# A change to a kernel

A Trainium2 kernel in raw Bass. Each change is traced through the code before it is run; then its result is given, and at the end why.

## The inputs

From the reference program:

~~~python
D_MODEL = 1024
BATCH = 1
SEQ = 512
DEPTH = 2
GRID_W = 64
CTX_LEN = 256
N_MIXERS = 2
N_ATT = (DEPTH + 1) // 2
N_RWKV = DEPTH // 2
HEAD_DIM = 64
ATT_Q_HEADS = D_MODEL // HEAD_DIM
ATT_KV_HEADS = ATT_Q_HEADS // 4
ATT_GROUP = ATT_Q_HEADS // ATT_KV_HEADS
WINDOW = 128
BLOCK = 128
ROPE_BASE = 10000.0
RWKV_HEADS = D_MODEL // HEAD_DIM
DECAY_LORA = 64
ICLR_LORA = 64
GATE_LORA = 128
D_FF = 4 * D_MODEL
NORM_EPS = 1e-6
GN_EPS = 64e-5
NEG_INF = -1e30
F32 = jnp.float32
PLE_DIM = 256
N_EVEN = (DEPTH + 1) // 2
N_ODD = DEPTH // 2
DA_HEADS = 4
DA_HEAD_DIM = 64
DA_V_DIM = 2 * DA_HEAD_DIM
DA_QK_WIDTH = DA_HEADS * 2 * DA_HEAD_DIM
DA_WIDTH = DA_HEADS * DA_V_DIM
HG_HEADS = 4
HG_KDIM = 128
HG_VDIM = 128
HG_KWIDTH = HG_HEADS * HG_KDIM
HG_WIDTH = HG_HEADS * HG_VDIM
HG_CHUNK = 64
DL_HEADS = 16
DL_HEAD_DIM = D_MODEL // DL_HEADS
DL_PAIRS = ((128, 1), (512, 4), (2048, 16))
FFN_DIM = 4 * D_MODEL
ROPE_THETA = 500000.0
ROT_DIM = 64 // 4
ALPHA = (2 * DEPTH) ** 0.25
def setup_inputs(seed=0):
    out = dict(first_inputs(seed))
    for name, value in second_inputs(seed + 1).items():
        if name != "x":
            out[name + "_2"] = value
    return out
def setup_inputs(seed=0):
    import zlib
    import numpy as np
    out = dict(_drawn_inputs(seed))
    spreads = {}
    factors = {'ada_b': 2.792,
     'att_q_gain': 8.0,
     'att_k_gain': 8.0,
     'att_sink': 8.0,
     'rwkv_w1': 5.484,
     'rwkv_w2': 5.829,
     'rwkv_gn_g': 3.213,
     'rwkv_gn_b': 46.947,
     'da_lambda_2': 5.601,
     'da_subln_g_2': 64.0,
     'hg_lb_logits_2': 26.859,
     'hg_norm_g_2': 64.0,
     'ple_norm_g_2': 4.297,
     'ln1_g_2': 4.101,
     'ln1_b_2': 4.279,
     'ln2_g_2': 4.182,
     'ln2_b_2': 4.528}
    for name, (base, spread) in spreads.items():
        noise = np.random.default_rng([zlib.crc32(name.encode()), seed]).standard_normal(out[name].shape)
        drawn = base * np.exp(spread * noise) if base else spread * noise
        out[name] = jnp.asarray(drawn.astype(out[name].dtype))
    for name, factor in factors.items():
        out[name] = (out[name] * factor).astype(out[name].dtype)
    return out
~~~

## The kernel

This version passes the check below. Parts that the changes do not touch are left out, as marked.

~~~python
# ... lines 1 to 4 stand in the diff
P = 128
F32 = mybir.dt.float32
F32R = mybir.dt.float32r
ALU = mybir.AluOpType
ACT = mybir.ActivationFunctionType
AX = mybir.AxisListType
MUL, ADD, SUB, MAX, MIN = ALU.mult, ALU.add, ALU.subtract, ALU.max, ALU.min
T = 512
TC = 256
TT = T + TC
CH = 64
RING = 3
# ... lines 17 to 22 left out
def _vec_layout():
    at = 0
    for name, n in [("adab0", 48), ("adab1", 48), ("n10", 8), ("n11", 8), ("n20", 8), ("n21", 8),
                    ("qg", 1), ("kg", 1), ("sink", 16), ("mu", 48), ("w0", 16), ("a0", 8), ("kk", 8),
                    ("ka", 8), ("rk", 8), ("gng", 8), ("gnb", 8), ("c", 16),
                    ("ln1g0", 8), ("ln1b0", 8), ("ln2g0", 8), ("ln2b0", 8), ("plg0", 8),
                    ("ln1g1", 8), ("ln1b1", 8), ("ln2g1", 8), ("ln2b1", 8), ("plg1", 8),
                    ("subg", 1), ("hgg", 1), ("lb", 8), ("lam", 4), ("e6", 1), ("e5", 1), ("egn", 1),
# ... lines 31 to 34 left out
NVEC = _vec_layout()
class Sig:
# ... lines 37 to 39 left out
    def up(self, *key, by=1):
        self.n += by
        assert not self.final or self.value[key] == self.n, (self.name, key)
        self.value[key] = self.n
        return self.sem, by
    def at(self, *key):
        assert not self.final or key in self.value, (self.name, key)
        return self.sem, self.value.get(key, 1)
    def all(self):
        return self.sem, max(self.value.values(), default=1)
# ... lines 50 to 93 left out
PANELS = _panels()
PIDX = {key: n for n, (key, _, _) in enumerate(PANELS)}
# ... lines 96 to 98 left out
    for p, (_, stage, kc) in enumerate(PANELS):
# ... lines 100 to 110 left out
UNITS, PUNITS, FIRST = _units()
def program(nc, ins, out_d, scratch):
    ctx = ExitStack()
    uid = [0]
    def alloc(stack, shape, dt=F32, name="t"):
        uid[0] += 1
        return stack.enter_context(nc.sbuf_tensor(f"{name}{uid[0]}", shape, dt))
    sigs = []
    def sig(name):
        sigs.append(Sig(ctx, nc, name))
        return sigs[-1]
# ... lines 122 to 124 left out
    B = [ctx.enter_context(nc.psum_tensor(f"ps{i}", [P, 512], F32)) for i in range(8)]
    CST = alloc(ctx, [P, 5, P], name="cst")
# ... lines 127 to 130 left out
    ADA = alloc(ctx, [P, 2, 6, 8, 2], name="ada")
# ... lines 132 to 135 left out
    ID, ONES, BONES = CST[:, 0, :], CST[:, 1, :], CST[:, 2, :]
# ... lines 137 to 141 left out
    def vec(name, i=0, n=1, rows=slice(0, P)):
        a = VCOLS[name][0] + i
        return VEC[rows, a:a + n]
    MAIN, CTX = (0, T, 0), (T, TC, 1)
    BOTH = [MAIN, CTX]
    w_in = [sig(f"panel_in{i}") for i in range(RING)]
# ... lines 148 to 150 left out
    def sp_panels(e, upto):
        while sent[0] <= upto:
            p = sent[0]
            if p >= RING:
                if PANELS[p - RING][2] == 0:
                    e.wait_ge(*raw_at(p - RING))
                else:
                    e.wait_ge(*w_lo.at(PUNITS[p - RING][-1]))
            e.dma_start(RW[p % RING][:, :], ins["w"][p]).then_inc(*w_in[p % RING].up(p, by=16))
            sent[0] += 1
# ... lines 161 to 167 left out
    def act_hi(e, u):
        p, kc, m, _, held, _ = UNITS[u]
        w = RW[p % RING][:, :].rearrange("p (k n) -> p k n", k=kc)[:, :, m * P:m * P + P]
        if m == 0:
            e.wait_ge(*w_in[p % RING].at(p))
        if held is not None:
            e.wait_ge(*unit_done[PANELS[UNITS[held][0]][1]].at("unit", held))
        e.activation(unit(u)[0][:, 0:kc, :], w, ACT.Copy).then_inc(*w_hi.up(u))
    def dve_lo(e, u):
        p, kc, m, _, _, _ = UNITS[u]
        w = RW[p % RING][:, :].rearrange("p (k n) -> p k n", k=kc)[:, :, m * P:m * P + P]
        hi, lo = unit(u)
        e.wait_ge(*w_hi.at(u))
        e.tensor_tensor(lo[:, 0:kc, :], w, hi[:, 0:kc, :].bitcast(F32), SUB).then_inc(*w_lo.up(u))
    def pe_tile(e, u, out, x):
        kc = UNITS[u][1]
        hi, lo = unit(u)
# ... lines 185 to 194 left out
    SG = alloc(stS, [P, 2, T], name="sg")
# ... lines 196 to 208 left out
    def start_act(e):
# ... lines 210 to 218 left out
        e.activation(SC[:, :, :], vec("c", 0, 16).rearrange("p (k c) -> p k c", c=2), ACT.Exp,
                     scale=-1.0).then_inc(*sc_ac.up("exp"))
# ... lines 221 to 276 left out
    class Norm:
# ... lines 278 to 313 left out
        def rate(self, e, s):
            r = self.sums(s)
            e.wait_ge(*self.mm.at(s))
            e.activation(r, B[self.banks[s]][:, 0:self.segs[s][1]], ACT.Ln, scale=1.0 / 1024,
                         bias=vec("e6")).then_inc(*self.ac.up("ln", s))
            e.wait_ge(*self.ac.at("ln", s))
            e.activation(r, r, ACT.Exp, scale=-0.5).then_inc(*self.ac.up("r", s))
        def act_step(self, e, i):
            if i < len(self.steps):
# ... lines 323 to 325 left out
                e.activation(q, q, ACT.Identity, scale=MOD[:, self.layer, self.which, k, c:c + 1],
                             bias=ADA[:, self.layer, 3 * self.which, k, c:c + 1]).then_inc(*self.ac.up("mod", s, k))
# ... lines 328 to 361 left out
    SQ, QR = n0.Q[0:2], n0.Q[2:4]
# ... lines 363 to 382 left out
        o, n, _ = BOTH[s]
# ... lines 384 to 386 left out
    def hsrc(hi, lo, sg):
        return lambda k: (hi[:, k, sg[0]:sg[0] + sg[1]], lo[:, k, sg[0]:sg[0] + sg[1]])
# ... lines 389 to 432 left out
    def qkv_pe(e):
        def norm(t):
# ... lines 435 to 478 left out
    def qkv_act(e):
        def norm(t):
# ... lines 481 to 488 left out
        for t, (m, s) in enumerate(QTILES):
            n = BOTH[s][1]
            q, sq = QR[t % 2][:, 0:n], SQ[t % 2][:, 0:n]
# ... lines 492 to 531 left out
    def qkv_dve(e):
# ... lines 533 to 541 left out
        def rope(t):
            if QTILES[t][1] == 1:
                return
            q, sq, d = QR[t % 2][:, :], SQ[t % 2][:, :], qk_dst(t)
# ... lines 546 to 639 left out
    def att_act(e):
        def scores(n):
            for j, (i, i0, b0, cnt) in enumerate(ATILES[n]):
# ... lines 643 to 648 left out
                e.activation(S4[n % 3][:, i, i0 * P:(i0 + cnt) * P], B[t % 4][:, 0:cnt * P], ACT.Copy,
                             scale=0.125).then_inc(*at_ac.up("score", t))
# ... lines 651 to 763 left out
        def __init__(self, u0, mm, ac, dv, src, segs, add, tail, then, ready=None):
# ... lines 765 to 811 left out
    def gated(layer, part):
        def add(e, m, sg, b):
            d = res(m, sg)
            return e.scalar_tensor_tensor(out=d, in0=b, scalar=ADA[:, layer, part, m, sg[2]:sg[2] + 1], in1=d,
                                          op0=MUL, op1=ADD)
        return add
# ... lines 818 to 825 left out
        def __init__(self, stage, src, segs, st, HH, HL, gate, alpha, tick, norm, tail=None, then=(), bank_read=None):
# ... lines 827 to 917 left out
                    e.tensor_tensor(r, r, r, MUL).then_inc(*self.dv.up("sq", f))
# ... lines 919 to 951 left out
    n1.hi, n1.lo = HH0, HL0
# ... lines 953 to 979 left out
    FE, BON, YS = scratch["fe"], scratch["bon"], scratch["ys"]
# ... lines 981 to 994 left out
    NB = alloc(stF, [P, 24], name="nb")
# ... lines 996 to 1010 left out
    MIXES = [(1, BOTH, 1, 0), (4, BOTH, 1, 1), (5, [MAIN], 2, 2), (0, [MAIN], 8, 4), (2, BOTH, 8, 12), (3, BOTH, 8, 20)]
# ... lines 1012 to 1014 left out
        o, n, _ = sg
# ... lines 1016 to 1024 left out
    def alone(e, s):
        if s.n:
            e.wait_ge(*s.now())
    def feat_pe(e):
        after(e, mlp0.dv)
        for s, sg in enumerate(BOTH):
# ... lines 1031 to 1034 left out
        def tile(g, i, s):
            t = FT_ORDER.index((g, i, s))
            mu, segs, nu, u0 = MIXES[g]
# ... lines 1038 to 1041 left out
            hi, lo = unit(u)
# ... lines 1043 to 1082 left out
        def bonus(m):
# ... lines 1084 to 1107 left out
    def feat_act(e):
        after(e, mlp0.mm, mlp0.dv, ad_dv)
        for s, sg in enumerate(BOTH):
# ... lines 1111 to 1118 left out
        for s, sg in enumerate(BOTH):
            o, n, c = sg
            for k in range(8):
                e.wait_ge(*fn_dv.at("mul", s, k))
                e.activation(H[:, k, o:o + n], H[:, k, o:o + n], ACT.Identity, scale=MOD[:, 1, 0, k, c:c + 1],
                             bias=ADA[:, 1, 0, k, c:c + 1]).then_inc(*fn_ac.up("h", s, k))
# ... lines 1125 to 1128 left out
        def mix(g):
            mu, segs, nu, u0 = MIXES[g]
# ... lines 1131 to 1163 left out
        for i in range(8):
# ... lines 1165 to 1167 left out
            for q in range(4 * i, 4 * i + 4):
# ... lines 1169 to 1173 left out
                e.activation(TM[j][:, 0:n], B[4 + q % 2][:, 0:n], ACT.Sigmoid,
                             bias=NB[:, 8 * d + m:8 * d + m + 1]).then_inc(*ft_ac.up("dec", q))
# ... lines 1176 to 1254 left out
    def feat_dve(e):
        after(e, mlp0.mm)
        for s, sg in enumerate(BOTH):
# ... lines 1258 to 1261 left out
        for s, sg in enumerate(BOTH):
# ... lines 1263 to 1275 left out
        def mix(g):
            mu, segs, nu, u0 = MIXES[g]
# ... lines 1278 to 1339 left out
        for t in range(18):
            if 0 < t < 17:
                kfloor(t - 1)
            if t < 16:
# ... lines 1344 to 1348 left out
                e.tensor_scalar(TM[j + 1][:, 0:n], TM[j][:, 0:n], vec("kk", m), None, MUL).then_inc(*ft_dv.up("kk", t))
# ... lines 1350 to 1356 left out
        for t in range(16):
# ... lines 1358 to 1360 left out
            else:
                e.wait_ge(*ft_ac.at("evac", 5, m, s))
                e.wait_ge(*ft_ac.at("bonus", m))
# ... lines 1364 to 1371 left out
    def feat_sp(e):
        e.wait_ge(*fn_dv.at("mul", 0, 7))
        e.dma_start(XSAVE, X[:, :, :]).then_inc(*x_out.up("x", by=16))
        sp_panels(e, PIDX["r", 0])
        for i in range(8):
            sp_panels(e, min(PIDX["r", 0] + (i + 4) // 2, PIDX["kr", 0] + 1))
            e.wait_ge(*ft_ac.at("evac", 3, i, 0))
            e.dma_start(fe_dst(1, i, MAIN), BS[:, i, :].rearrange("p (c t) -> p c t", t=CH)).then_inc(*r_out.up(i, by=16))
# ... lines 1380 to 1385 left out
            for s, (o, n, _) in enumerate(BOTH):
                e.wait_ge(*ft_ac.at("at", i, s))
                e.dma_start(ATS[i, :, o:o + n], TM[8 + s][:, 0:n]).then_inc(*at_out[s].up(i, by=16))
        def rates(t):
# ... lines 1390 to 1392 left out
            if t > 2:
                e.wait_ge(*ft_dv.at("gate", t - 3))
# ... lines 1395 to 1400 left out
        for t in range(16):
            m, s = KV[t]
            n, j = BOTH[s][1], 4 * (t % 3)
            sp_panels(e, PIDX["kr", 0] + (m + 5) // 2)
# ... lines 1405 to 1407 left out
                    "p (c t) -> p c t", t=CH)).then_inc(*tm_out[j + x].up("k", t, by=16))
            if t < 13:
                rates(t + 3)
        for t in range(16):
            m, s = KV[t]
            n = BOTH[s][1]
            sp_panels(e, PIDX["vr", 0] + min(3, (m + 5) // 2))
            e.wait_ge(*ft_ac.at("evac", 5, m, s))
            e.dma_start(fe_dst(6, m, BOTH[s]), TM[t % 12][:, 0:n].rearrange(
                "p (c t) -> p c t", t=CH)).then_inc(*tm_out[t % 12].up("v", t, by=16))
            if s == 0:
                e.wait_ge(*ft_dv.at("bon", m))
# ... lines 1420 to 1437 stand in the diff
    x_room = [X[:, 2 * j:2 * j + 2, :].rearrange("p a (h n) -> p (a h) n", n=CH) for j in range(4)]
    UV = [[x_room[0], x_room[1]], [x_room[2], x_room[3]]]
    BT = [[alloc(stW, [P, 16, CH], name="bt") for _ in range(2)] for _ in range(2)]
    XA = [alloc(stW, [P, 8, CH], name="xa") for _ in range(2)]
    XT = [[alloc(stW, [P, 8, CH], name="xt") for _ in range(2)] for _ in range(2)]
    QQ = [alloc(stW, [P, 8, CH], name="qq") for _ in range(2)]
    ZZ = [alloc(stW, [P, 8, CH], name="zz") for _ in range(2)]
    SS = [alloc(stW, [P, 8, CH], name="ss") for _ in range(2)]
    YY = [alloc(stW, [P, 8, CH], name="yy") for _ in range(2)]
    IN16 = alloc(stW, [P, 16, 16], name="in16")
    RI = alloc(stW, [P, 16, 16], name="ri")
    RT = alloc(stW, [P, 16, 16], name="rt")
    TP = alloc(stW, [P, 16, 16], name="tp")
    ZERO = GX[2][:, :, :].rearrange("p h n -> p (h n)")[:, 0:1040]
    stW.close()
    sn_mm, sn_ac, sn_dv = [[sig(f"scan_{x}{d}") for d in range(2)] for x in ("mm", "act", "dve")]
    sn_po = sig("scan_pool")
# ... lines 1455 to 1460 stand in the diff
    NCH = 12
# ... lines 1462 to 1467 stand in the diff
            if new:
                yield from (("g", d, i + 2, 4) for d in range(2))
            if i >= 0:
                yield from (("z", d, i, 1) for d in range(2))
                yield from (("u", d, i, 1) for d in range(2))
                if i < NCH - 1:
                    yield from (("s", d, i, 1) for d in range(2))
                if is_main(i):
                    yield from (("y", d, i, 1) for d in range(2))
            if new:
                yield from (("bt", d, i + 2, 2) for d in range(2))
            for d in range(2):
# ... lines 1480 to 1489 left out
    SPLACE = {tile: n for n, tile in enumerate(STILES)}
    def sbank(*tile):
        return B[SPLACE[tile] % 8]
    def sbank_free(e, *tile):
        if SPLACE[tile] >= 8:
            seg, d, i, k = STILES[SPLACE[tile] - 8]
            if seg in ("bt", "v", "z", "y", "u"):
                e.wait_ge(*sn_ac[d].at(seg, i, k))
            if seg not in ("bt", "v", "z", "y"):
                e.wait_ge(*sn_dv[d].at(seg, i, k))
    def half(par):
        return slice(64 * par, 64 * par + 64)
    fl = lambda b: b[:, :].rearrange("p (a t) -> p a t", t=CH)
# ... lines 1503 to 1508 left out
    def scan_pe(e):
        scan_start(e)
        for seg, d, i, _ in SEGS:
            mm, ac, dv = sn_mm[d], sn_ac[d], sn_dv[d]
            ar, bk, G, uv, bt, xa, xt, qq = (AR[d][i % 3], BK[d], GG[d][i % 3], UV[d][i % 2], BT[d][i % 2], XA[d],
# ... lines 1514 to 1516 left out
            if seg == "g":
                n2 = 2 if is_main(i) else 1
                e.wait_ge(*dv.at("tilde", i))
# ... lines 1520 to 1576 left out
            elif seg == "z":
# ... lines 1578 to 1582 left out
                e.wait_ge(*(dv.at("state", i - 1) if i else sn_set.at("s", d)))
# ... lines 1584 to 1602 left out
            else:
# ... lines 1604 to 1606 left out
                if i == NCH - 1:
# ... lines 1608 to 1612 left out
    def chunk_done(e, d, i):
        e.wait_ge(*sn_mm[d].at("y" if is_main(i) else "s", i))
    def scan_act(e):
# ... lines 1616 to 1621 left out
        def gates(d, i):
            e.wait_ge(*sn_dv[d].at("f", i))
            if i > 0:
                e.wait_ge(*sn_dv[d].at("tilde", i - 1))
            e.activation(EP[d][:, :, :], EM[d][:, :, :], ACT.Exp, scale=-DECAY).then_inc(*sn_ac[d].up("ep", i))
            e.activation(EM[d][:, :, :], EM[d][:, :, :], ACT.Exp, scale=DECAY).then_inc(*sn_ac[d].up("em", i))
        def b2(d, i):
            e.wait_ge(*sn_dv[d].at("b", i))
            if i > 0:
                e.wait_ge(*sn_mm[d].at("bt", i - 1))
            e.activation(BK[d][:, :, 2, :], BK[d][:, :, 0, :], ACT.Copy).then_inc(*sn_ac[d].up("b2", i))
        def load(d, i):
            c, first = CHUNKS[d][i], 1 if CHUNKS[d][i] < 8 else 2
            if i > 0:
                e.wait_ge(*sn_dv[d].at("tilde", i - 1))
            if i > 1:
                e.wait_ge(*sn_mm[d].at("v", i - 2, 1))
            e.dma_start(LD[d][:, 4 * d, :, :], FE[c, :, 5 * d, :, :]).then_inc(*sn_d[d].up(i, by=16))
            e.dma_start(LD[d][:, first - d:5 - d, :, :], FE[c, :, first:5, :, :]).then_inc(*sn_ld[d].up(i, by=16))
            e.dma_start(VV[d][i % 2][:, :, :], FE[c, :, 6, :, :]).then_inc(*sn_v[d][i % 2].up(i, by=16))
        def z(d, i):
            e.wait_ge(*sn_mm[d].at("z", i))
            if i > 0:
                e.wait_ge(*sn_mm[d].at("u", i - 1))
            e.activation(ZZ[d][:, :, :], fl(sbank("z", d, i, 0)), ACT.Copy).then_inc(*sn_ac[d].up("z", i, 0))
        def u(d, i):
            e.wait_ge(*sn_mm[d].at("u", i))
            e.activation(UV[d][i % 2][half(0), 0:16:2, :], fl(sbank("u", d, i, 0))[half(0), :, :], ACT.Copy).then_inc(
# ... lines 1650 to 1655 stand in the diff
        def bt(d, i):
            e.wait_ge(*sn_mm[d].at("bt", i))
            for par in range(2):
                e.activation(BT[d][i % 2][:, par:16:2, :], fl(sbank("bt", d, i, par)), ACT.Copy).then_inc(
                    *sn_ac[d].up("bt", i, par))
        def v(d, i):
            for hf in range(2):
                src = sbank("v", d, i, hf)[0:64, :].rearrange("p (j a c) -> p j a c", j=4, a=2)
                e.wait_ge(*sn_mm[d].at("v", i, hf))
                e.activation(UV[d][i % 2][0:64, 8 * hf + 1:8 * hf + 8:2, :], src[:, :, 1, :], ACT.Copy).then_inc(
                    *sn_ac[d].up("vo", i, hf))
                e.activation(UV[d][i % 2][64:128, 8 * hf:8 * hf + 8:2, :], src[:, :, 0, :], ACT.Copy).then_inc(
                    *sn_ac[d].up("v", i, hf))
        for i in range(-3, NCH):
            new, next_ = 0 <= i + 2 < NCH, i + 3 < NCH
# ... lines 1671 to 1682 left out
            for d in range(2):
                if is_main(i):
# ... lines 1685 to 1688 left out
            if next_:
                b2(0, i + 3)
            if new:
                if i > 0:
                    chunk_done(e, 0, i)
                    chunk_done(e, 1, i)
                v(0, i + 2)
                v(1, i + 2)
            if next_:
                b2(1, i + 3)
    def scan_dve(e):
        scan_start(e)
# ... lines 1701 to 1706 stand in the diff
            F = EM[d]
            e.wait_ge(*sn_d[d].at(i))
            if i > 0:
                e.wait_ge(*sn_dv[d].at("tilde", i - 1))
            e.tensor_scalar(F[:, :, 0:1], D[:, :, MID:MID + 1], -1.0, None, MUL).then_inc(*sn_dv[d].up("f0", i))
            e.tensor_tensor(F[:, :, 1:CH + 1], D, D[:, :, MID:MID + 1].broadcast_to([P, 8, CH]), SUB).then_inc(
                *sn_dv[d].up("f", i))
        def tilde(d, i, part):
            L = [LD[d][:, j, :, :] for j in range(5)]
            r, k, kk, b = L[1:5] if d == 0 else L[0:4]
            ar, bk, fx = AR[d][i % 3], BK[d], FX[d][i % 3]
            past, now = slice(0, CH), slice(1, CH + 1)
            up, down = EP[d], EM[d]
            ga, gr, gb = ((up[:, :, past], up[:, :, now], down[:, :, now]) if d == 0 else
                          (down[:, :, now], down[:, :, past], up[:, :, past]))
            if part == 0:
                e.wait_ge(*sn_ac[d].at("em", i))
# ... lines 1724 to 1726 left out
                if i > 0:
                    e.wait_ge(*sn_mm[d].at("bt", i - 1))
                    e.wait_ge(*sn_ac[d].at("b2", i - 1))
                e.tensor_tensor(bk[:, :, 0, :], gb, b, MUL).then_inc(*sn_dv[d].up("b", i))
                e.tensor_tensor(ar[:, :, 0, :], ga, kk, MUL).then_inc(*sn_dv[d].up("a", i))
                return
            e.tensor_tensor(bk[:, :, 1, :], gb, k, MUL).then_inc(*sn_dv[d].up("k", i))
            if is_main(i):
                e.tensor_tensor(ar[:, :, 1, :], gr, r, MUL).then_inc(*sn_dv[d].up("r", i))
            first, last = (down[:, :, 0], up[:, :, CH]) if d == 0 else (up[:, :, CH], down[:, :, 0])
            e.tensor_copy(fx[:, 0, :], first).then_inc(*sn_dv[d].up("fx0", i))
            e.tensor_copy(fx[:, 1, :], last).then_inc(*sn_dv[d].up("tilde", i))
        def u(d, i):
            e.wait_ge(*sn_mm[d].at("u", i))
            e.tensor_copy(UV[d][i % 2][half(1), 1:16:2, :], fl(sbank("u", d, i, 0))[half(1), :, :]).then_inc(
                *sn_dv[d].up("u", i, 0))
        def s(d, i):
            S, g = SS[d], GS[d]
            if i:
                e.wait_ge(*sn_dv[d].at("state", i - 1))
            e.tensor_tensor(g[:, :], FX[d][i % 3][:, 1, :], FX[d][(i + 1) % 3][:, 0, :], MUL).then_inc(*sn_dv[d].up("gs", i))
            chunk_done(e, d, i)
            e.tensor_tensor(S[:, :, :], S[:, :, :], fl(sbank("s", d, i, 0)), ADD).then_inc(*sn_dv[d].up("s", i, 0))
            e.wait_ge(*sn_dv[d].at("s", i, 0))
            e.tensor_tensor(S[:, :, :], S[:, :, :], g[:, :].unsqueeze(2).broadcast_to([P, 8, CH]), MUL).then_inc(
                *sn_dv[d].up("state", i))
        def g(d, i):
            n2 = P if is_main(i) else CH
# ... lines 1755 to 1757 left out
            elif i == 2:
                e.wait_ge(*sn_zero.all())
            for hf in range(2):
                e.wait_ge(*sn_mm[d].at("g", i, hf))
                for par in range(2):
                    h0 = 8 * hf + par
                    e.tensor_tensor(GG[d][i % 3][:, h0:h0 + 7:2, 0:n2],
                                    sbank("g", d, i, 2 * hf + par)[:, :].rearrange("p (j n) -> p j n", j=4)[:, :, 0:n2],
                                    MG[:, d:d + 1, 0:n2].broadcast_to([P, 4, n2]), MUL).then_inc(
                                        *sn_dv[d].up("g", i, 2 * hf + par))
        def q(d, i, seg):
            e.wait_ge(*sn_mm[d].at(seg, i))
            if seg == "q4" and i > 0:
                e.wait_ge(*sn_mm[d].at("x5", i - 1))
            if seg == "q5":
                e.wait_ge(*sn_mm[d].at("x4", i))
            lev = int(seg[1]) - 4
            e.tensor_tensor(QQ[d][:, :, :], fl(sbank(seg, d, i, 0)), ML[:, 1 - d, lev:lev + 1, :].broadcast_to([P, 8, CH]),
                            MUL).then_inc(*sn_dv[d].up(seg, i, 0))
        def x4(d, i):
            e.wait_ge(*sn_mm[d].at("x4a", i))
            e.tensor_tensor(XA[d][:, :, :], XA[d][:, :, :], fl(sbank("x4", d, i, 0)), ADD).then_inc(*sn_dv[d].up("x4", i, 0))
            e.wait_ge(*sn_mm[d].at("x4", i))
            e.tensor_tensor(XT[d][i % 2][:, :, :], XT[d][i % 2][:, :, :], fl(sbank("x4", d, i, 1)), ADD).then_inc(
# ... lines 1782 to 1816 left out
    def scan_pool(e):
        scan_start(e)
        e.wait_ge(*sn_tab.all())
        for i in range(NCH):
# ... lines 1821 to 1828 left out
            for j in range(1, 15):
                n = 15 - j
                alone(e, sn_po)
                e.tensor_tensor(TP[:, 0:n, 0:j], RI[:, j + 1:16, j:j + 1].broadcast_to([P, n, j]),
                                RI[:, j:j + 1, 0:j].broadcast_to([P, n, j]), MUL).then_inc(*sn_po.up("tp", i, j))
                alone(e, sn_po)
                e.tensor_tensor(RI[:, j + 1:16, 0:j], RI[:, j + 1:16, 0:j], TP[:, 0:n, 0:j], ADD).then_inc(
                    *sn_po.up("ri", i, j))
            alone(e, sn_po)
            e.tensor_copy(RT[:, :, :], RI[:, :, :].rearrange("p a b -> p b a")).then_inc(*sn_po.up("rt", i))
    def scan_sp(e):
        scan_start(e)
        e.wait_ge(*sn_set.at("zero"))
        for n, t in enumerate((IR, IT)):
            e.dma_start(t.rearrange("d a p n -> (d a p) n"), ZERO[:, :]).then_inc(*sn_zero.up(n, by=16))
        def blocks_out(d, i):
            e.wait_ge(*sn_dv[d].at("g", i, 3))
# ... lines 1846 to 1850 left out
        def inverses(i):
            e.wait_ge(*sn_po.at("ri", i, 14))
            e.wait_ge(*sn_zero.all())
# ... lines 1854 to 1860 left out
            for d in range(2):
                if i > 0:
                    e.wait_ge(*sn_mm[d].at("q5", i - 1))
                    e.wait_ge(*sn_dv[d].at("x4", i - 1, 0))
                if i > 1:
                    e.wait_ge(*sn_mm[d].at("u", i - 2))
                for par in range(2):
                    e.dma_start(XA[d][half(par), :, :], heads((IR, IT)[d], d, par)).then_inc(
                        *sn_x[d].up("xa", i, par, by=16))
                    e.dma_start(XT[d][i % 2][half(par), :, :], heads((IT, IR)[d], d, par)).then_inc(
                        *sn_x[d].up(*((i,) if par else ("xt", i)), by=16))
        def gather(i):
            e.wait_ge(*sn_a.at("out", i))
            if i > 0:
                e.wait_ge(*sn_po.at("r1", i - 1))
            e.dma_start(IN16[:, :, :], blocks(IA)).then_inc(*sn_g.up(i, by=16))
        for i in range(-3, NCH):
            if 0 <= i + 2 < NCH:
# ... lines 1879 to 1885 stand in the diff
                        *sn_y[d].up(i, by=16))
# ... lines 1887 to 2007 stand in the diff
    n2 = Norm("norm2", stM, res, HH1, HL1, [MAIN], 1, 1, (6,), [(k, 0) for k in range(8)])
# ... lines 2009 to 2015 stand in the diff
    def mlp1_act(e):
        n2.rate(e, 0)
        for i in range(9):
            n2.act_step(e, i)
            if i == 1:
                act_hi(e, mlp1.u0 + 1)
            if i == 5:
                act_hi(e, mlp1.u0 + 2)
        mlp1.act(e)
    def mlp1_dve(e):
        for i in range(10):
            n2.dve_step(e, i)
            if i == 1:
                dve_lo(e, mlp1.u0 + 1)
            if i == 6:
                dve_lo(e, mlp1.u0 + 2)
        mlp1.dve(e)
    class LayerNorm:
        def __init__(self, name, Q, A, M, R, g, b, hi, lo):
            self.mm, self.ac, self.dv = sig(name + "_sum"), sig(name + "_act"), sig(name + "_dve")
            self.Q, self.A, self.M, self.R = Q, A, M, R
            self.g, self.b, self.hi, self.lo = g, b, hi, lo
        def tile_act(self, e, i, ready):
            pass
        def tile_dve(self, e, i, ready):
# ... lines 2041 to 2043 left out
            if i > 1:
                e.wait_ge(*self.dv.at("sum", i - 1))
            e.tensor_tensor(self.A[:, :], X[:, 0, :] if i == 1 else self.A[:, :], X[:, i, :], ADD).then_inc(
                *self.dv.up("sum", i))
        def total(self, e):
            e.wait_ge(*self.dv.at("sum", 7))
            e.matmul(B[6][:, :], ONES, self.A[:, :], start=True, stop=True).then_inc(*self.mm.up("mean"))
        def squares(self, e):
            for k in range(8):
                e.wait_ge(*self.ac.at("sq", k))
                e.matmul(B[7][:, :], ONES, self.Q[k % 3][:, :], start=k == 0, stop=k == 7).then_inc(*self.mm.up(k))
        def act_rate(self, e):
            e.wait_ge(*self.mm.at("mean"))
            e.activation(self.M[:, :], B[6][:, :], ACT.Copy, scale=1.0 / 1024).then_inc(*self.ac.up("mean"))
            for k in range(8):
# ... lines 2059 to 2061 left out
                e.activation(self.Q[k % 3][:, :], X[:, k, :], ACT.Square).then_inc(*self.ac.up("sq", k))
            e.wait_ge(*self.mm.at(7))
            e.activation(self.R[:, :], B[7][:, :], ACT.Ln, scale=1.0 / 1024, bias=vec("e5")).then_inc(*self.ac.up("ln"))
            e.wait_ge(*self.ac.at("ln"))
            e.activation(self.R[:, :], self.R[:, :], ACT.Exp, scale=-0.5).then_inc(*self.ac.up("r"))
        def act_step(self, e, k):
            if k < 8:
                e.wait_ge(*self.dv.at("mul", k))
                e.activation(X[:, k, :], X[:, k, :], ACT.Identity, scale=vec(self.g, k),
                             bias=vec(self.b, k)).then_inc(*self.ac.up("x", k))
# ... lines 2072 to 2074 left out
        def dve_mean(self, e):
            e.wait_ge(*self.ac.at("mean"))
            for k in range(8):
                e.tensor_tensor(X[:, k, :], X[:, k, :], self.M[:, :], SUB).then_inc(*self.dv.up("sub", k))
        def dve_step(self, e, k):
            if k == 0:
                e.wait_ge(*self.ac.at("r"))
            if k < 8:
                e.wait_ge(*self.ac.at("sq", k))
                e.tensor_tensor(X[:, k, :], X[:, k, :], self.R[:, :], MUL).then_inc(*self.dv.up("mul", k))
            if k > 1:
                j = k - 2
                e.wait_ge(*self.ac.at("hi", j))
                e.tensor_tensor(self.lo[:, j, :], X[:, j, :], self.hi[:, j, :].bitcast(F32),
                                SUB).then_inc(*self.dv.up("lo", j))
# ... lines 2090 to 2108 left out
    class Ffn:
        def __init__(self, l, dv):
# ... lines 2111 to 2116 left out
            A, M, R = [alloc(st, [P, T], name="l" + x) for x in "amr"]
# ... lines 2118 to 2291 left out
    AAS = [[alloc(stE, [P, CH], name="aa") for _ in range(2)] for _ in range(2)]
# ... lines 2293 to 2301 left out
    mlp1.tail = Parts(ev_ac, ev_dv, EXH, EXL)
# ... lines 2303 to 2327 left out
    def ev_half(e, t, h):
        hi, lo = unit(EU + t)
# ... lines 2330 to 2651 left out
    def even_dve(e):
# ... lines 2653 to 2766 left out
        def head(h, s):
# ... lines 2768 to 2771 left out
            def intra(c):
                A, bk = AAS[x][c // 2 % 2], hbank(h, "a", c)
# ... lines 2774 to 2850 left out
            e.tensor_tensor(EXL[:, k, :], EOM[:, k, :], EXH[:, k, :].bitcast(F32), SUB).then_inc(*ev_dv.up("lo", k))
# ... lines 2852 to 2855 left out
            e.tensor_tensor(EXL[:, k, :], EOM[:, k, :], EXH[:, k, :].bitcast(F32), SUB).then_inc(*ev_po.up("lo", k))
    stO = ExitStack()
# ... lines 2858 to 3063 left out
            e.tensor_tensor(OXL[:, k, :], OOM[:, k, :], OXH[:, k, :].bitcast(F32), SUB).then_inc(*od_dv.up("lo", k))
# ... lines 3065 to 3225 left out
def lay_out(inp):
    f = np.float32
    g = {k: np.asarray(v) for k, v in inp.items()}
    vec = np.zeros((P, NVEC), f)
# ... lines 3230 to 3320 left out
def kernel(**inputs):
# ... lines 3322 to 3330 left out
    scratch = {
        "fe": nc.dram_tensor("s_fe", (12, P, 7, 8, CH), dt, kind="Internal").ap(),
        "at": nc.dram_tensor("s_at", (8, P, TT), dt, kind="Internal").ap(),
        "bon": nc.dram_tensor("s_bon", (P, 8, T), dt, kind="Internal").ap(),
# ... lines 3335 to 3337 left out
        "it": nc.dram_tensor("s_it", (2, 2, 32, 1040), dt, kind="Internal").ap(),
        "ys": nc.dram_tensor("s_ys", (2, 8, P, 8 * CH), dt, kind="Internal").ap(),
# ... lines 3340 to 3346 left out
~~~

## The check

Each version is built for the chip and then run in the instruction-level simulator with its race detector on. The run must end, and the outputs must be finite and agree with the reference within bounds. A version can fail by a data race, a semaphore race, a deadlock, NaN or inf, wrong values, a read of memory that it has not written, or a refusal by the build. The simulator fills memory that was never written with NaN and refuses most reads of bytes that still belong to an earlier tile.

## Change 1, to the kernel above

~~~diff
--- before.py
+++ after.py
@@ -1,4 +1,5 @@
 from contextlib import ExitStack
+import math
 import numpy as np
 import concourse.bass as bass
 from concourse import mybir
@@ -1420,18 +1421,27 @@
                 e.dma_start(BON[:, m, :], BS[:, m, :]).then_inc(*bon_out.up(m, by=16))
     stC.close()
     IA, IR, IT = scratch["ia"], scratch["ir"], scratch["it"]
+    stL = ExitStack()
+    LATE = alloc(stL, [P, 12320], name="late")
+    CM = alloc(stL, [P, P], name="cm")
+    def late(at, *shape):
+        x = LATE[:, at:at + math.prod(shape)]
+        return x.rearrange("p (a b) -> p a b", a=shape[0]) if len(shape) == 2 else x.rearrange(
+            "p (a b c) -> p a b c", a=shape[0], b=shape[1])
+    LD = [late(2560 * d, 5, 8, CH) for d in range(2)]
+    EP = [late(5120 + 520 * d, 8, CH + 1) for d in range(2)]
+    EM = [late(6160 + 520 * d, 8, CH + 1) for d in range(2)]
+    VV = [[late(7200 + 1024 * d + 512 * j, 8, CH) for j in range(2)] for d in range(2)]
+    BK = [late(9248 + 1536 * d, 8, 3, CH) for d in range(2)]
+    YA = [late(4096 * d, 8, 8, CH) for d in range(2)]
+    BO = late(8192, 8, T)
     stW = ExitStack()
     MG = alloc(stW, [P, 2, P], name="mg")
     ML = alloc(stW, [P, 2, 2, CH], name="ml")
     EYE = alloc(stW, [P, 16, 16], name="eye")
-    LD = [alloc(stW, [P, 5, 8, CH], name="ld") for _ in range(2)]
-    VV = [[alloc(stW, [P, 8, CH], name="vv") for _ in range(2)] for _ in range(2)]
-    EP = [alloc(stW, [P, 8, CH + 1], name="ep") for _ in range(2)]
-    EM = [alloc(stW, [P, 8, CH + 1], name="em") for _ in range(2)]
     FX = [[alloc(stW, [P, 2, 8], name="fx") for _ in range(3)] for _ in range(2)]
     GS = [alloc(stW, [P, 8], name="gs") for _ in range(2)]
     AR = [[alloc(stW, [P, 8, 2, CH], name="ar") for _ in range(3)] for _ in range(2)]
-    BK = [alloc(stW, [P, 8, 3, CH], name="bk") for _ in range(2)]
     panel_room = [w[:, :].rearrange("p (h n) -> p h n", n=P) for w in RW]
     GX = [alloc(stW, [P, 16, P], name="gg") for _ in range(3)]
     GG = [panel_room, [x[:, :, :] for x in GX]]
@@ -1455,6 +1465,7 @@
     sn_ld, sn_y, sn_x = [[sig(f"scan_{x}{d}") for d in range(2)] for x in ("in", "y_stored", "inv_in")]
     sn_v = [[sig(f"scan_v{d}_{j}") for j in range(2)] for d in range(2)]
     sn_d = [sig(f"scan_decays_in{d}") for d in range(2)]
+    rd_in = sig("read_in")
     sn_a, sn_g, sn_r = sig("blocks_out"), sig("blocks_in"), sig("inverses_out")
     sn_set, sn_tab, sn_zero, x_back = sig("scan_set"), sig("scan_tables"), sig("scan_zeroed"), sig("x_back")
     CHUNKS = [[8, 9, 10, 11] + list(range(8)), [11, 10, 9, 8] + list(range(7, -1, -1))]
@@ -1462,6 +1473,12 @@
     MID = CH // 2 - 1
     def is_main(i):
         return i >= 4
+    def is_late(i):
+        return i >= NCH - 2
+    def late_free(e):
+        for d in range(2):
+            e.wait_ge(*sn_dv[d].at("tilde", NCH - 1))
+            e.wait_ge(*sn_mm[d].at("v", NCH - 1, 1))
     def scan_order():
         for i in range(-2, NCH):
             new, mid = i + 2 < NCH, 0 <= i + 1 < NCH
@@ -1650,6 +1667,11 @@
                 *sn_ac[d].up("u", i, 0))
         def y(d, i):
             e.wait_ge(*sn_mm[d].at("y", i))
+            if is_late(i):
+                late_free(e)
+                e.activation(YA[d][:, CHUNKS[d][i], :, :], fl(sbank("y", d, i, 0)), ACT.Copy).then_inc(
+                    *sn_ac[d].up("y", i, 0))
+                return
             if i > 4:
                 e.wait_ge(*sn_y[d].at(i - 1))
             e.activation(YY[d][:, :, :], fl(sbank("y", d, i, 0)), ACT.Copy).then_inc(*sn_ac[d].up("y", i, 0))
@@ -1701,6 +1723,8 @@
         e.memset(ZERO[:, :], 0.0).then_inc(*sn_set.up("zero"))
         for d in range(2):
             e.memset(SS[d][:, :, :], 0.0).then_inc(*sn_set.up("s", d))
+        e.scalar_tensor_tensor(out=CM[:, :], in0=BONES, scalar=-1.0 / 64, in1=ID, op0=MUL,
+                               op1=ADD).then_inc(*sn_set.up("cm"))
         e.wait_ge(*sn_tab.all())
         def gates(d, i):
             D = LD[d][:, 4 * d, :, :]
@@ -1879,7 +1903,14 @@
                 blocks_out(0, i + 2)
                 blocks_out(1, i + 2)
                 gather(i + 2)
-            if is_main(i):
+            if i == NCH - 2:
+                late_free(e)
+                e.dma_start(BO[:, :, :], BON).then_inc(*rd_in.up("bonus", by=16))
+                for d, c in enumerate((0, 2)):
+                    e.wait_ge(*sn_y[d].at(i - 1))
+                    e.dma_start(YA[d][:, c:c + 6, :, :], YS[d, c:c + 6].rearrange("c p (a t) -> p c a t", t=CH)).then_inc(
+                        *rd_in.up("y", d, by=16))
+            if is_main(i) and not is_late(i):
                 for d in range(2):
                     e.wait_ge(*sn_ac[d].at("y", i, 0))
                     e.dma_start(YS[d, CHUNKS[d][i]].rearrange("p (a t) -> p a t", t=CH), YY[d][:, :, :]).then_inc(
@@ -1887,121 +1918,125 @@
             if 0 <= i + 2 < NCH:
                 inverses(i + 2)
     stO = ExitStack()
-    TR = [[alloc(stO, [P, T], name="tr") for _ in range(2)] for _ in range(4)]
-    YA = [alloc(stO, [P, 8, 8, CH], name="ya") for _ in range(2)]
-    BO = alloc(stO, [P, 8, T], name="bo")
+    TA = [alloc(stO, [P, T], name="ta") for _ in range(6)]
+    TB = [alloc(stO, [P, T], name="tb") for _ in range(4)]
     split_buffers("wor", stO)
     RH, RL = alloc(stO, [P, 8, T], F32R, "oh"), alloc(stO, [P, 8, T], F32R, "ol")
     stO.close()
+    stL.close()
     stS.close()
-    rd_in, rd_mm, rd_ac, rd_dv, rd_po = [sig("read_" + x) for x in ("in", "mm", "act", "dve", "pool")]
+    rd_mm, rd_ac, rd_dv, rd_po = [sig("read_" + x) for x in ("mm", "act", "dve", "pool")]
     raw_read[PIDX["g2"]] = (rd_mm, ("gate", 15))
     unit_done["wor"] = rd_mm
     v3 = lambda z: z[:, :].rearrange("p (c t) -> p c t", t=CH)
-    def rbank(n, p):
-        return B[(12 * (n // 4) + 4 * p + n % 4) % 8]
+    def cbank(n):
+        return B[(n + 2) % 3]
+    def vbank(n):
+        return B[3 + n % 2]
+    def gbank(n):
+        return B[5 + n % 3]
     def scan_end(e):
         after(e, *sn_mm, *sn_ac, *sn_dv, sn_po, *sn_y, *sn_x)
-    def rbank_read(e, n, p):
-        x = 12 * (n // 4) + 4 * p - 8
-        if x < 0:
-            return
-        m, q = 4 * (x // 12) + n % 4, x % 12 // 4
-        e.wait_ge(*(rd_ac.at("ln", m) if q == 1 else rd_dv.at("mean" if q == 0 else "gate", m)))
-    def tr_free(e, n):
-        if n > 3:
-            m = (n - 4) // 2
-            e.wait_ge(*rd_dv.at("lo", m))
     def read_sp(e):
         scan_end(e)
+        sp_panels(e, PIDX["wor", 1])
         e.dma_start(X[:, :, :], XSAVE).then_inc(*x_back.up("x", by=16))
-        for d in range(2):
-            e.dma_start(YA[d][:, :, :, :], YS[d].rearrange("c p (a t) -> p c a t", t=CH)).then_inc(*rd_in.up("y", d, by=16))
-        e.dma_start(BO[:, :, :], BON).then_inc(*rd_in.up("bonus", by=16))
     def read_pool(e):
-        scan_end(e)
-        e.wait_ge(*rd_in.all())
-        for n in range(16):
-            tr_free(e, n)
-            alone(e, rd_po)
-            e.tensor_copy(v3(TR[n % 4][0]), YA[n % 2][:, :, n // 2, :]).then_inc(*rd_po.up(n))
+        e.wait_ge(*rd_in.at("bonus"))
+        e.tensor_tensor(BO[:, :, :], BO[:, :, :], vec("gnb", 0, 8).unsqueeze(2).broadcast_to([P, 8, T]),
+                        ADD).then_inc(*rd_po.up("bias"))
+        for n in range(17):
+            if n < 16:
+                a = TA[n % 6]
+                e.wait_ge(*rd_dv.at("norm", n))
+                alone(e, rd_po)
+                e.tensor_tensor(a[:, :], a[:, :], BO[:, n // 2, :], ADD).then_inc(*rd_po.up("bonus", n))
+            if n > 0 and n % 2 == 0:
+                a0, a1 = TA[(n - 2) % 6], TA[(n - 1) % 6]
+                e.wait_ge(*rd_dv.at("gate", n - 1))
+                alone(e, rd_po)
+                e.tensor_tensor(a0[:, :], a0[:, :], a1[:, :], ADD).then_inc(*rd_po.up("sum", n // 2 - 1))
     def read_pe(e):
         scan_end(e)
+        e.wait_ge(*rd_in.at("y", 1))
+        e.wait_ge(*sn_set.at("cm"))
         p = PIDX["g2"]
         WG = RW[p % RING]
-        e.wait_ge(*w_in[p % RING].at(p))
-        for q in range(4):
-            for n in range(4 * q, 4 * q + 4):
-                rbank_read(e, n, 0)
-                e.wait_ge(*rd_po.at(n))
-                e.matmul(rbank(n, 0)[:, :], BONES, TR[n % 4][0][:, :], start=True, stop=True).then_inc(*rd_mm.up("mean", n))
-            for n in range(4 * q, 4 * q + 4):
-                rbank_read(e, n, 1)
+        for i in range(18):
+            n = i
+            if n < 16:
+                if n > 2:
+                    e.wait_ge(*rd_dv.at("norm", n - 3))
+                e.matmul(v3(cbank(n)), CM[:, :], YA[n % 2][:, :, n // 2, :], start=True, stop=True).then_inc(
+                    *rd_mm.up("center", n))
+            n = i - 1
+            if 0 <= n < 16:
+                if n > 1:
+                    e.wait_ge(*rd_ac.at("ln", n - 2))
                 e.wait_ge(*rd_ac.at("sq", n))
-                e.matmul(rbank(n, 1)[:, :], BONES, TR[n % 4][1][:, :], start=True, stop=True).then_inc(*rd_mm.up("var", n))
-            for n in range(4 * q, 4 * q + 4):
+                e.matmul(vbank(n)[:, :], BONES, TB[n % 4][:, :], start=True, stop=True).then_inc(*rd_mm.up("var", n))
+            n = i - 2
+            if n >= 0:
                 m, d = n // 2, n % 2
-                rbank_read(e, n, 2)
-                e.matmul(rbank(n, 2)[:, :], WG[:, d * 1024 + m * P:d * 1024 + m * P + P], SG[:, d, :], start=True,
+                if n > 2:
+                    e.wait_ge(*rd_dv.at("gate", n - 3))
+                if n == 0:
+                    e.wait_ge(*w_in[p % RING].at(p))
+                e.matmul(gbank(n)[:, :], WG[:, d * 1024 + m * P:d * 1024 + m * P + P], SG[:, d, :], start=True,
                          stop=True).then_inc(*rd_mm.up("gate", n))
-        e.wait_ge(*rd_dv.at("lo", 7))
         pj_wor.pe(e)
     def read_act(e):
         scan_end(e)
-        for u in range(2):
-            act_hi(e, FIRST["wor"] + u)
-        for q in range(4):
-            for n in range(4 * q, 4 * q + 4):
-                a, b = TR[n % 4]
-                e.wait_ge(*rd_dv.at("mean", n))
-                tr_free(e, n)
-                e.activation(b[:, :], a[:, :], ACT.Square).then_inc(*rd_ac.up("sq", n))
-            for n in range(4 * q, 4 * q + 4):
-                b = TR[n % 4][1]
+        for i in range(21):
+            n = i
+            if n < 16:
+                e.wait_ge(*rd_mm.at("center", n))
+                if n > 3:
+                    e.wait_ge(*rd_dv.at("norm", n - 4))
+                e.activation(TB[n % 4][:, :], cbank(n)[:, :], ACT.Square).then_inc(*rd_ac.up("sq", n))
+            n = i - 1
+            if 0 <= n < 16:
+                b = TB[n % 4]
                 e.wait_ge(*rd_mm.at("var", n))
-                e.activation(b[:, :], rbank(n, 1)[:, :], ACT.Ln, scale=1.0 / 64, bias=vec("egn")).then_inc(*rd_ac.up("ln", n))
+                e.activation(b[:, :], vbank(n)[:, :], ACT.Ln, scale=1.0 / 64, bias=vec("egn")).then_inc(*rd_ac.up("ln", n))
                 e.wait_ge(*rd_ac.at("ln", n))
                 e.activation(b[:, :], b[:, :], ACT.Exp, scale=-0.5).then_inc(*rd_ac.up("r", n))
-            for n in range(4 * q, 4 * q + 4):
-                a = TR[n % 4][0]
-                e.wait_ge(*rd_dv.at("norm", n))
-                e.activation(a[:, :], a[:, :], ACT.Identity, scale=vec("gng", n // 2), bias=vec("gnb", n // 2)).then_inc(
-                    *rd_ac.up("aff", n))
-            for n in range(4 * q + 1, 4 * q + 4, 2):
-                a0 = TR[(n - 1) % 4][0]
-                e.wait_ge(*rd_dv.at("sum", n))
-                e.activation(RH[:, n // 2, :], a0[:, :], ACT.Copy).then_inc(*rd_ac.up("hi", n // 2))
+            n = i - 4
+            if n > 0 and n % 2:
+                e.wait_ge(*rd_po.at("sum", n // 2))
+                e.activation(RH[:, n // 2, :], TA[(n - 1) % 6][:, :], ACT.Copy).then_inc(*rd_ac.up("hi", n // 2))
+            if i in (5, 8):
+                act_hi(e, FIRST["wor"] + (0 if i == 5 else 1))
         pj_wor.act(e)
     def read_dve(e):
         scan_end(e)
-        for u in range(2):
-            dve_lo(e, FIRST["wor"] + u)
-        e.wait_ge(*rd_in.all())
-        for q in range(4):
-            for n in range(4 * q, 4 * q + 4):
-                a = TR[n % 4][0]
-                e.wait_ge(*rd_mm.at("mean", n))
-                e.scalar_tensor_tensor(out=a[:, :], in0=rbank(n, 0)[:, :], scalar=-1.0 / 64, in1=a[:, :], op0=MUL,
-                                       op1=ADD).then_inc(*rd_dv.up("mean", n))
-            for n in range(4 * q, 4 * q + 4):
-                a, b = TR[n % 4]
+        for i in range(2, 21):
+            n = i - 2
+            if n < 16:
+                b = TB[n % 4]
                 e.wait_ge(*rd_ac.at("r", n))
-                e.tensor_tensor(a[:, :], a[:, :], b[:, :], MUL).then_inc(*rd_dv.up("norm", n))
-            for n in range(4 * q, 4 * q + 4):
-                a, m = TR[n % 4][0], n // 2
-                e.wait_ge(*rd_ac.at("aff", n))
-                e.tensor_tensor(a[:, :], a[:, :], BO[:, m, :], ADD).then_inc(*rd_dv.up("bonus", n))
+                if n > 5:
+                    e.wait_ge(*rd_dv.at("lo", (n - 6) // 2))
+                e.scalar_tensor_tensor(out=TA[n % 6][:, :], in0=cbank(n)[:, :], scalar=vec("gng", n // 2), in1=b[:, :],
+                                       op0=MUL, op1=MUL).then_inc(*rd_dv.up("norm", n))
+            n = i - 5
+            if n > 0 and n % 2:
+                m = n // 2
+                e.wait_ge(*rd_ac.at("hi", m))
+                e.tensor_tensor(RL[:, m, :], TA[(n - 1) % 6][:, :], RH[:, m, :].bitcast(F32), SUB).then_inc(
+                    *rd_dv.up("lo", m))
+            n = i - 3
+            if 0 <= n < 16:
+                a = TA[n % 6]
+                e.wait_ge(*rd_po.at("bonus", n))
                 e.wait_ge(*rd_mm.at("gate", n))
-                e.wait_ge(*rd_dv.at("bonus", n))
-                e.tensor_tensor(a[:, :], a[:, :], rbank(n, 2)[:, :], MUL).then_inc(*rd_dv.up("gate", n))
-                if n % 2:
-                    a0 = TR[(n - 1) % 4][0]
-                    e.wait_ge(*rd_dv.at("gate", n))
-                    e.tensor_tensor(a0[:, :], a0[:, :], a[:, :], ADD).then_inc(*rd_dv.up("sum", n))
-                    e.wait_ge(*rd_ac.at("hi", m))
-                    e.tensor_tensor(RL[:, m, :], a0[:, :], RH[:, m, :].bitcast(F32), SUB).then_inc(*rd_dv.up("lo", m))
+                e.tensor_tensor(a[:, :], a[:, :], gbank(n)[:, :], MUL).then_inc(*rd_dv.up("gate", n))
+            if i in (6, 9):
+                dve_lo(e, FIRST["wor"] + (0 if i == 6 else 1))
         e.wait_ge(*x_back.at("x"))
         pj_wor.dve(e)
+    def wor_ready(s, k):
+        return rd_dv.at("lo", k) if k else rd_dv.at("norm", 13)
     stM = ExitStack()
     split_buffers("mlp1", stM)
     HH1, HL1 = alloc(stM, [P, 8, T], F32R, "hh"), alloc(stM, [P, 8, T], F32R, "hl")
@@ -2009,7 +2044,7 @@
     EU = FIRST["even"]
     mlp1 = Mlp("mlp1", res, [MAIN], stM, HH1, HL1, lambda m, sg: ADA[:, 1, 5, m, 0:1], None, None, n2, None, (EU, EU + 1))
     stM.close()
-    pj_wor = Proj(FIRST["wor"], rd_mm, rd_ac, rd_dv, lambda sg: hsrc(RH, RL, sg), [MAIN], gated(1, 2), n2, (mlp1.u0,))
+    pj_wor = Proj(FIRST["wor"], rd_mm, rd_ac, rd_dv, lambda sg: hsrc(RH, RL, sg), [MAIN], gated(1, 2), n2, (mlp1.u0,), wor_ready)
     def mlp1_pe(e):
         n2.total(e, 0)
         mlp1.pe(e)
~~~

### Trace

1. Hunks in order.
- `import math`.
- `LATE` [P, 12320] and `CM` [P, P] are added on `stL`. `LD`, `EP`, `EM`, `VV`, `BK` become views of `LATE`, as do the new `YA` and `BO`.
- `rd_in` is made earlier.
- `is_late` and `late_free` are added.
- ACT `y` writes `YA` for i = 10, 11.
- DVE builds `CM` and signals `sn_set` "cm".
- SP at i = 10 loads `BO` and twelve chunks of `YA`, all on `rd_in`. Late `YS` stores are dropped.
- The read stage is rewritten: `TA` (6), `TB` (4), banks `cbank` 0-2, `vbank` 3-4, `gbank` 5-7, and new Pool work.
- `pj_wor` gains `wor_ready`.

2. View arithmetic. `LD` is 2560 each, 0 to 5120. `EP` is 520 each to 6160, and `EM` to 7200. `VV` is four of 512 to 9248. `BK` is two of 1536 to 12320, exactly the width. `YA` is 4096 each to 8192 and `BO` runs to 12288. The live scan views are disjoint from one another, and `YA` and `BO` deliberately lie over them. `math.prod` and both rearrange forms match the shapes (three sizes, or two for `BO`).

3. Can `YA` or `BO` be written while scan views are still used? `YA[0]` covers `LD[0]` and part of `LD[1]`. `YA[1]` covers the rest of `LD[1]`, then `EP`, `EM` and most of `VV[0]`. `BO` covers 32 columns of `VV[0][1]`, then `VV[1]` and `BK`. `late_free` waits for `tilde` 11 and matmul `v` 11 half 1, in both directions. `tilde` 11 is the last DVE use of `LD`, `EP` and `EM`. The `v` matmuls read `VV`. The printed `g` and `bt` pieces for chunk 11 come before the tail of the i = 9 group, and the Trainium skill (TensorE page) states that MATMULs complete in program order. Any later `bk` reader would sit in omitted lines of `scan_pe`; none is printed.

4. Could `late_free` block ACT or SP for ever? ACT reaches `y(d, 10)` in iteration 10. Chunk 11's load and `b2` are issued at i = 8 (i + 3 = 11), and `v(d, 11)` at i = 9. PE issues the chunk 11 `bt` at i = 9. SP's `inverses(11)` is issued at i = 9, before its wait at i = 10. What is awaited does not depend on iteration 10, so this closes.

5. Chunk coverage. `CHUNKS[0][10]`, `[11]` are 6, 7; `CHUNKS[1][10]`, `[11]` are 1, 0. SP loads 0..5 for d = 0 and 2..7 for d = 1. Each `YA[d]` gets all eight chunks once, with no overlap between ACT and DMA. The loads wait `sn_y[d].at(9)`. Earlier stores are serialised by the reuse of `YY`, since ACT waits `sn_y[d].at(i - 1)`, so that full count means chunks 4..9 are in DRAM.

6. `CM` is `-BONES/64 + ID`, written by DVE once and signalled after "s". PE waits `sn_set.at("cm")`. With block-ones in `BONES`, the product is the centred value. `vec("gng")` is then applied together with the rate, `gnb` is folded into `BO`, and the gate multiplies after the bonus is added. That is the same algebra as the removed mean, norm, affine, bonus, gate chain.

7. Read-stage rotation. `cbank(0..3)` = 2, 0, 1, 2, and centre 3 waits norm 0. `vbank(2)` = 3 waits ln 0. `gbank(3)` = 5 waits gate 0. `TB[0]` at n = 4 waits norm 0. `TA[0]` at n = 6 waits lo 0, which follows hi 0 and Pool's sum 0, so slot 1 at n = 7 is free as well. Last trip: norm 15 waits lo 4, issued on DVE at i = 14, before norm 15 at i = 17.

8. Is there a cycle at the first pair? DVE gate 1 (i = 4) needs Pool bonus 1 and PE gate 1 (PE i = 3). Pool iteration 2 does bonus 2 after norm 2, also DVE i = 4 and ahead of gate 1, then sum 0 after gate 1. ACT hi 0 at i = 5 needs sum 0; DVE lo 0 at i = 6 needs hi 0. Before that, ACT sq 5 needs centre 5, which needs norm 2. Everything points backwards, so no cycle appears.

9. `wor_ready` at k = 0 waits norm 13, later on DVE than lo 0, which also frees bank 0 (`cbank(13)`). k = 7 waits lo 7, after all norms and gates. `Proj`'s bank choice is left out, so no finding rests on it. `wor` panels are sent after `scan_end`.

10. Operand legality. Pool touches `BO`, `TA` and `VEC`, all in SBUF. DVE `scalar_tensor_tensor` has one PSUM tensor input. The centre matmul writes 512 fp32, one bank. No illegal operand is found. The full SBUF sum cannot be formed from the printed lines.

11. Next, `rd_in`. SP does `e.dma_start(BO[:, :, :], BON).then_inc(*rd_in.up("bonus", by=16))`, then for each d `*rd_in.up("y", d, by=16)`. Targets are therefore bonus 16, y0 32, y1 48. Consumers: `read_pe` waits `rd_in.at("y", 1)`, that is 48, which only all three can reach. `read_pool` waits `rd_in.at("bonus")`, that is 16. Can another increment meet that 16?

12. Between the `BO` load and the `YA` loads SP waits only on `sn_y[d].at(9)`, which concerns earlier `YS` stores. Nothing waits on `rd_in` before the second and third DMAs are issued, so all three may be in flight. The Trainium skill's DMA page states that two DMAs in flight on one semaphore can fill each other's count, and that DMAs on the same queue are not ordered. The value 16 can thus come from y0 alone, or from partial counts of two loads.

13. Does another Pool wait cover it? The old `read_pool` had `scan_end(e)` and `rd_in.all()`; both are gone. Even the kept `scan_end` list does not name `rd_in`. The next Pool instruction reads and writes `BO` at once: `e.tensor_tensor(BO[:, :, :], BO[:, :, :], vec("gnb", 0, 8)...`. It may run on bytes not yet landed, and the late DMA would then overwrite the biased values. The printed lines contain nothing that closes this.

14. Weighing. The geometry, late-free waits, rotation and algebra close on the printed lines. The open fault is the wait for 16 on `rd_in`, which increments of the `YA` loads can meet. A data race on `BO` is its consequence, but the ambiguous wait comes first. The forecast is a semaphore race at the first instruction of `read_pool`; the remaining doubt is whether the detector treats loads of one queue as ordered.

Verdict before the run: it fails with a semaphore race (chance of passing: 14 in 100).

### Result

The version failed with a semaphore race.

~~~text
SemaphoreRace: Pool (I-36775) waits for semaphore $182 read_in >= 16, which can be met by SP (I-37810) (incremented it to 16) and also by SP (I-37814) (incremented it to 48): on hardware the wait may pass after either.
~~~

## Trying a fix

Steps 11 to 13 found it: Pool (I-36775) is the `BO` addition, which waits for `read_in` at 16, and SP (I-37814), reaching 48, is the second `YA` load. Pool must wait for 48, which needs all three loads and no further semaphore.

~~~diff
--- before.py
+++ after.py
@@ -1943,5 +1943,5 @@
         e.dma_start(X[:, :, :], XSAVE).then_inc(*x_back.up("x", by=16))
     def read_pool(e):
-        e.wait_ge(*rd_in.at("bonus"))
+        e.wait_ge(*rd_in.all())
         e.tensor_tensor(BO[:, :, :], BO[:, :, :], vec("gnb", 0, 8).unsqueeze(2).broadcast_to([P, 8, T]),
                         ADD).then_inc(*rd_po.up("bias"))
~~~

`rd_in.all()` is 48, and three loads of 16 give no more, so no partial count can pass it and `BO` has landed. Pool is only held until the `YA` loads land; PE already waits for them before `center` 0, so no cycle is added. The remaining risk is a second fault that the race hid, likely in left-out bank or panel code of `Proj`, or in the values. A pass is more likely than not. Chance of passing: 79 in 100.

The patched version passed the check.

The run confirms that waiting for 48 removes the ambiguous wait; the patched version was not run on a chip. The patch cures the fault with more order than needed: the `gnb` addition reads only `BO` and `VEC`, yet now waits for both `YA` loads. It gives up the overlap of that addition with those loads. A semaphore of its own for the `BO` load is the other place to mend.

## Why change 1 failed

The deciding rule is on the Trainium skill's DMA page: two in-flight DMAs sharing one semaphore can fill each other's count, and issue on the same queue does not order their completions. Here the increments of the `YA` loads are ordered neither after Pool's wait for 16 nor after the increments of the `BO` load that it counts. Before the change, `rd_in.all()` in `read_pool` asked for the full total ahead of the copies out of `YA`, and DVE, which then read `BO`, had the same wait; the `gnb` addition on Pool is new.

By that page a chip could be harmed too: Pool could add `gnb` to `BO` bytes not yet landed, or have its result overwritten. That was not run on a chip.

The trace in hindsight. Steps 11 to 13 decided it, and they hold. Step 2 gives two sizes to `BO` alone; `EP`, `EM` and `VV` are also made with two, which the two-size rearrange form fits. Step 5's "chunks 4..9" are iterations 4 to 9: the stored chunks are 0 to 5 for d = 0 and 7 down to 2 for d = 1, as the loads require. Step 3 left open a late reader of `BK` in the left-out matmul lines, and step 9 left open the bank choice in the left-out body of `Proj`. The patched version keeps the overlaid views, `late_free`, the bank rotation and `wor_ready` unchanged and passed, so for this check those doubts are settled.

To carry over. When a wait asks for less than the total of a semaphore that several in-flight DMAs raise, check that each increment it does not count is ordered after the wait or after the increments it counts; otherwise the other DMAs can supply all or part of that count.
